# A change to a kernel

A Trainium2 kernel in raw Bass. Each change is traced through the code before it is run; then its result is given, and at the end why.

## The inputs

From the reference program:

~~~python
D_MODEL = 1024
BATCH = 1
SEQ = 256
DEPTH = 2
D_FF = 2816
HEAD_DIM_A = 64
N_HEADS_A = 8
N_KV_HEADS_A = 2
GROUP_A = N_HEADS_A // N_KV_HEADS_A
WINDOW = 128
BLOCK = 128
N_HEADS_B = 8
Q_LORA_RANK = 256
KV_LORA_RANK = 128
QK_NOPE_DIM = 64
QK_ROPE_DIM = 32
QK_DIM_B = QK_NOPE_DIM + QK_ROPE_DIM
V_DIM_B = 64
ROPE_BASE = 10000.0
WIDTH_A = N_HEADS_A * HEAD_DIM_A
WIDTH_B = N_HEADS_B * V_DIM_B
IN_SPLITS = (WIDTH_A, N_KV_HEADS_A * HEAD_DIM_A, N_KV_HEADS_A * HEAD_DIM_A,
             Q_LORA_RANK, KV_LORA_RANK, QK_ROPE_DIM, D_MODEL, D_MODEL)
IN_WIDTH = sum(IN_SPLITS)
IN_OFFSETS = tuple(int(o) for o in np.cumsum(IN_SPLITS)[:-1])
EPS = 1e-6
NEG = -1e30
kernel_name = "hybrid_swa_sink_mla_gated_macaron"
_drawn_inputs = setup_inputs
def setup_inputs(seed: int = 0) -> dict:
    key = jax.random.key(seed)
    ks = iter(jax.random.split(key, 32))
    L = DEPTH
    def w(shape, fan_in):
        return jax.random.normal(next(ks), shape, jnp.float32) * fan_in ** -0.5
    def gain(shape):
        return 1.0 + 0.02 * jax.random.normal(next(ks), shape, jnp.float32)
    x = jax.random.normal(next(ks), (BATCH, SEQ, D_MODEL), jnp.float32)
    start = jax.random.randint(next(ks), (BATCH, 1), 0, 4096, dtype=jnp.int32)
    positions = start + jnp.arange(SEQ, dtype=jnp.int32)[None, :]
    return {
        "x": x,
        "positions": positions,
        "ffn1_norm": gain((L, D_MODEL)),
        "ffn1_w_gate": w((L, D_MODEL, D_FF), D_MODEL),
        "ffn1_w_up": w((L, D_MODEL, D_FF), D_MODEL),
        "ffn1_w_down": w((L, D_FF, D_MODEL), D_FF),
        "mix_norm": gain((L, D_MODEL)),
        "w_in": w((L, D_MODEL, IN_WIDTH), D_MODEL),
        "swa_q_norm": gain((L, HEAD_DIM_A)),
        "swa_k_norm": gain((L, HEAD_DIM_A)),
        "swa_sinks": 0.5 * jax.random.normal(next(ks), (L, N_HEADS_A), jnp.float32),
        "mla_q_lora_norm": gain((L, Q_LORA_RANK)),
        "mla_w_uq": w((L, Q_LORA_RANK, N_HEADS_B * QK_DIM_B), Q_LORA_RANK),
        "mla_kv_lora_norm": gain((L, KV_LORA_RANK)),
        "mla_w_ukv": w((L, KV_LORA_RANK, N_HEADS_B * (QK_NOPE_DIM + V_DIM_B)), KV_LORA_RANK),
        "mla_q_norm": gain((L, QK_DIM_B)),
        "mla_k_norm": gain((L, QK_DIM_B)),
        "w_branch_a": w((L, WIDTH_A, D_MODEL), WIDTH_A),
        "w_branch_b": w((L, WIDTH_B, D_MODEL), WIDTH_B),
        "w_out": w((L, D_MODEL, D_MODEL), D_MODEL),
        "ffn2_norm": gain((L, D_MODEL)),
        "ffn2_w_gate": w((L, D_MODEL, D_FF), D_MODEL),
        "ffn2_w_up": w((L, D_MODEL, D_FF), D_MODEL),
        "ffn2_w_down": w((L, D_FF, D_MODEL), D_FF),
    }
def setup_inputs(seed=0):
    import zlib
    import numpy as np
    out = dict(_drawn_inputs(seed))
    spreads = {}
    factors = {'ffn1_norm': 4.458,
     'mix_norm': 6.258,
     'swa_q_norm': 8.0,
     'swa_k_norm': 8.0,
     'swa_sinks': 22.968,
     'mla_q_lora_norm': 8.0,
     'mla_kv_lora_norm': 8.0,
     'mla_q_norm': 8.0,
     'mla_k_norm': 8.0,
     'ffn2_norm': 5.159}
    for name, (base, spread) in spreads.items():
        noise = np.random.default_rng([zlib.crc32(name.encode()), seed]).standard_normal(out[name].shape)
        drawn = base * np.exp(spread * noise) if base else spread * noise
        out[name] = __import__('jax').numpy.asarray(drawn.astype(out[name].dtype))
    for name, factor in factors.items():
        out[name] = (out[name] * factor).astype(out[name].dtype)
    return out
~~~

## The kernel

This version passes the check below. Parts that the changes do not touch are left out, as marked.

~~~python
from contextlib import ExitStack
import numpy as np
import concourse.bass as bass
from concourse import mybir
F32 = mybir.dt.float32
F32R = mybir.dt.float32r
I32 = mybir.dt.int32
ALU = mybir.AluOpType
ACT = mybir.ActivationFunctionType
AX = mybir.AxisListType.X
P = 128
D_MODEL, SEQ, DEPTH, D_FF = 1024, 256, 2, 2816
TT = SEQ // P
KC = D_MODEL // P
HALF = 512
HA, DA, GA = 8, 64, 4
HB, NOPE, ROPE, VB = 8, 64, 32, 64
QKB = NOPE + ROPE
QRANK, KVRANK = 256, 128
EPS = 1e-6
NEG = -1e30
SCALE_A = DA ** -0.5
SCALE_B = float(np.float32(QKB ** -0.5))
FB = D_FF // P
GU_COLS = 2 * KC * P
DN_COLS = D_MODEL
PROJ_COLS = 512 + 128 + 128 + QRANK + KVRANK + ROPE
Q0, K0, V0, CQ0, CKV0, KR0 = 0, 512, 640, 768, 1024, 1152
UQ_COLS = HB * QKB
UKV_COLS = HB * (NOPE + VB)
MIX = ([("gate", 0)] + [("proj", k) for k in range(KC)] + [("gate", j) for j in range(1, 4)]
# ... lines 32 to 34 left out
UKV, UQ, GATE4, BRANCH, OUT = KC + 4, KC + 5, KC + 7, KC + 11, KC + 15
MIX_SLOTS = 3
MIX_COLS = {"proj": PROJ_COLS, "gate": GU_COLS, "uq": UQ_COLS, "ukv": UKV_COLS, "branch": GU_COLS, "out": GU_COLS}
MIX0 = FB
FFN2_0 = FB + len(MIX)
BLOCKS = 2 * FB + len(MIX)
def at_block(kind, j):
    return MIX0 + MIX.index((kind, j))
assert FB % 2 == 0 and len(MIX) % MIX_SLOTS == 0
GATE_BANK = ((0, 1), (2, 1), (3, 2), (3, 2))
BRANCH_BANK = (0, 1, 3, 2)
A_ORDER, A_BANK = (0, 4, 1, 5, 2, 6, 3, 7), (4, 5, 6, 7, 4, 5, 6, 7)
Q_BANK, K_BANK, K_ORDER = (4, 5, 6, 7), (0, 1, 3, 7), (3, 0, 1, 2)
X_BANK = (2, 3, 4, 6, 5, 7, 2, 3)
RS_BANK = 5
PROJ_GROUPS = ((0, 384), (384, 768), (768, PROJ_COLS))
PROJ_BANK = ((4, 5, 2), (6, 7, 3))
RS_STEPS = 2
A_GAIN = [SCALE_A * 2.0 ** (8.0 * (h + 1) / HA) for h in range(HA)]
TWO_PI = 2 * np.pi
TWO_PI_PARTS = (6.28125, float(np.float32(TWO_PI - 6.28125) // 2 ** -20 * 2 ** -20), 0.0)
TWO_PI_PARTS = TWO_PI_PARTS[:2] + (float(np.float32(TWO_PI - TWO_PI_PARTS[0] - TWO_PI_PARTS[1])),)
HALF_PI = float(np.float32(np.pi / 2))
PI_IN = 3.1415925
ROUND = 1.5 * 2.0 ** 23
TAB_STEPS = 7 + 2 * 11
V_STEPS = 18
SEGS = 3
class Signal:
    def __init__(self, sem, per_layer, first=0):
        self.sem, self.per_layer, self.first = sem, per_layer, first
    def at(self, layer, k):
        return layer * self.per_layer + (k + 1 + self.first)
def build(nc, x_in, pos_in, cols_in, rows_in, w_ffn, w_proj, w_gate, w_uq, w_ukv, w_branch, w_out,
          masks_in, freq_in, out):
    with ExitStack() as ctx:
        def sb(name, shape, dt=F32):
            return ctx.enter_context(nc.sbuf_tensor(name, shape, dt))
        def signal(name, per_layer, first=0):
            return Signal(ctx.enter_context(nc.semaphore(name)), per_layer, first)
# ... lines 75 to 91 left out
        proj = sb("proj", [P, TT, PROJ_COLS])
        sq = sb("sq", [P, TT * HB * QKB])
        qTA = sb("qTA", [P, 4, SEQ])
        kTA = sb("kTA", [P, SEQ])
        qkB_PT = sb("qkB_PT", [P, 2 * TT * HB * QKB])
        qB = qkB_PT[:, 0:TT * HB * QKB].rearrange("p (t n) -> p t n", t=TT)
        kB = qkB_PT[:, TT * HB * QKB:].rearrange("p (t n) -> p t n", t=TT)
        PT = qkB_PT[:, :].rearrange("p (h n) -> p h n", h=HB)
        qTB = sb("qTB", [QKB, HB, SEQ])
        kTB = sb("kTB", [QKB, HB, SEQ])
        S = sb("S", [P, HB, SEGS * P])
# ... lines 103 to 105 left out
        SG = sb("SG", [P, KC, HALF])
# ... lines 107 to 117 left out
        cols = sb("cols", [P, 7 + 3 * KC])
        rows = sb("rows", [P, 2 * ROPE + HA])
        cg = sb("cg", [P, 2, TT, ROPE])
        sg = sb("sg", [P, 2, TT, ROPE])
        krr = sb("krr", [P, TT, ROPE])
        krt = sb("krt", [P, 2, TT, ROPE])
# ... lines 124 to 133 left out
        ssQ, varQ, rsQ = small[:, 80:96], small[:, 96:112], small[:, 112:128]
        ssK, varK, rsK, ssR = small[:, 128:144], small[:, 144:160], small[:, 160:176], small[:, 176:178]
        top, ntop, den, sinkx = small[:, 202:218], small[:, 218:234], small[:, 234:250], small[:, 250:266]
# ... lines 137 to 142 left out
        ps = ctx.enter_context(nc.psum_tensor("ps", [P, 8, HALF], F32))
# ... lines 144 to 146 left out
        gu_used = signal("gu_used", BLOCKS, 2)
# ... lines 148 to 194 left out
        tanh_done = signal("tanh_done", KC)
# ... lines 196 to 207 left out
        q_scaled = signal("q_scaled", 1)
        a_T = signal("a_T", GA + 1)
        q_sq = signal("q_sq", 1)
        q_ss = signal("q_ss", 1)
        q_var = signal("q_var", 1)
        q_rs = signal("q_rs", 1)
        q_rot = signal("q_rot", 1)
# ... lines 215 to 219 left out
        b_ps = signal("b_ps", 8)
        bq_T = signal("bq_T", 4)
        bk_T = signal("bk_T", 4)
# ... lines 223 to 227 left out
        rden_done = signal("rden_done", 4)
        pn_done = signal("pn_done", 2 * HB)
        pt_ps = signal("pt_ps", 2 * HB)
        pt_act = signal("pt_act", HB)
        pt_dve = signal("pt_dve", HB)
        def pt_copied(l, br, h):
            sig = (pt_dve, pt_act)[h // 4]
            return sig.sem, sig.at(l, br * 4 + h % 4)
        ot_ps = signal("ot_ps", 4)
        ot_hi = signal("ot_hi", 4)
        ot_lo = signal("ot_lo", 4)
# ... lines 239 to 347 left out
            def then(ins):
                step[0] += 1
                ins.then_inc(tab.sem, 1)
                pool.wait_ge(tab.sem, step[0])
# ... lines 352 to 407 left out
        def _(act):
# ... lines 409 to 413 left out
            for l in range(DEPTH):
                def split_mix(k):
                    m, ncols = k % MIX_SLOTS, MIX_COLS[MIX[k][0]]
                    act.wait_ge(mix_in[m].sem, l * mix_in[m].per_layer + 16 * (k // MIX_SLOTS + 1))
                    if k < 2:
                        act.wait_ge(gu_used.sem, gu_used.at(l, MIX0 + k - 2))
                    elif k == 2:
                        act.wait_ge(d_used.sem, d_used.at(l, FB - 1))
                    else:
                        act.wait_ge(gu_used.sem, gu_used.at(l, MIX0 + k - MIX_SLOTS))
                    act.activation(mix_hi[m][:, 0:ncols], mix_raw[m][:, 0:ncols], ACT.Copy).then_inc(hi_gu.sem, 1)
# ... lines 425 to 578 left out
                act.wait_ge(gu_used.sem, gu_used.at(l, at_block("proj", KC - 1)))
# ... lines 580 to 583 left out
                def gate_tanh(c, t):
                    if t == 0:
                        act.wait_ge(gate_full.sem, gate_full.at(l, c))
                    else:
                        act.wait_ge(gu_used.sem, gu_used.at(l, at_block("gate", 2 * c + 1)))
                    act.activation(SG[:, 2 * c + t, :], ps[:, GATE_BANK[c][t], :], ACT.Tanh, scale=half_rs[:, t:t + 1])\
                       .then_inc(tanh_done.sem, 1)
# ... lines 591 to 624 left out
                def exps(br, heads):
                    for h in heads:
                        act.wait_ge(top_done.sem, top_done.at(l, 2 * br + h // 4))
                        for t, (a, b) in enumerate(((0, P), (P, SEGS * P))):
                            ins = act.activation(S[:, h, a:b], S[:, h, a:b], ACT.Exp, bias=ntop[:, 2 * h + t:2 * h + t + 1],
                                                 scale=(SCALE_A, SCALE_B)[br], accum_out=den[:, 2 * h + t:2 * h + t + 1])
                        ins.then_inc(p_done.sem, 1)
                exps(0, range(4))
                act.wait_ge(gu_used.sem, gu_used.at(l, at_block("uq", 1)))
                act.wait_ge(k_var.sem, k_var.at(l, 0))
                act.activation(sq[:, :].rearrange("p (b n) -> p b n", b=4), ps[:, 4:8, 0:HB * QKB // 2], ACT.Square)\
                   .then_inc(q_sq.sem, 1)
                split_mix(GATE4 + 2)
                def copy_pt(br):
                    for h in range(4, HB):
                        act.wait_ge(pt_ps.sem, pt_ps.at(l, br * HB + h))
                        act.activation(PT[:, h, :], ps[:, 4 + h % 4, 0:SEGS * P], ACT.Copy).then_inc(pt_act.sem, 1)
                def o_high(br):
                    for c in range(2):
                        act.wait_ge(ot_ps.sem, ot_ps.at(l, 2 * br + c))
                        act.activation(oTh[:, 4 * br + 2 * c:4 * br + 2 * c + 2, :].rearrange("p c n -> p (c n)"),
                                       ps[:, c, :], ACT.Copy).then_inc(ot_hi.sem, 1)
                def exp_sinks(half):
                    cells = slice(half * HB, (half + 1) * HB)
                    act.activation(esink[:, cells], sinkx[:, cells], ACT.Exp).then_inc(sink_out.sem, 1)
                exps(0, range(4, 6))
                gate_tanh(2, 0)
                exps(0, range(6, HB))
                exp_sinks(0)
                exp_sinks(1)
                gate_tanh(2, 1)
                split_mix(GATE4 + 3)
                split_mix(BRANCH)
                for f in range(4):
                    act.wait_ge(b_ps.sem, b_ps.at(l, f))
                    act.activation(qTB[:, 2 * f:2 * f + 2, :].rearrange("p h n -> p (h n)"), ps[0:QKB, Q_BANK[f], :],
                                   ACT.Copy, scale=cols[0:QKB, 5:6]).then_inc(bq_T.sem, 1)
                gate_tanh(3, 0)
                for i, f in enumerate(K_ORDER):
                    act.wait_ge(b_ps.sem, b_ps.at(l, 4 + i))
                    act.activation(kTB[:, 2 * f:2 * f + 2, :].rearrange("p h n -> p (h n)"), ps[0:QKB, K_BANK[f], :],
                                   ACT.Copy, scale=cols[0:QKB, 6:7]).then_inc(bk_T.sem, 1)
                copy_pt(0)
                split_mix(BRANCH + 1)
                o_high(0)
                exps(1, range(HB))
                gate_tanh(3, 1)
                split_mix(BRANCH + 2)
                split_mix(BRANCH + 3)
                copy_pt(1)
                o_high(1)
                split_mix(OUT)
                split_mix(OUT + 1)
# ... lines 678 to 693 left out
        def _(dve):
# ... lines 695 to 698 left out
            for l in range(DEPTH):
                def split_mix(k):
                    m, ncols = k % MIX_SLOTS, MIX_COLS[MIX[k][0]]
                    dve.wait_ge(hi_gu.sem, hi_gu.at(l, MIX0 + k))
                    dve.tensor_tensor(mix_lo[m][:, 0:ncols], mix_raw[m][:, 0:ncols], mix_hi[m][:, 0:ncols].bitcast(F32),
                                      ALU.subtract).then_inc(lo_gu.sem, 1)
# ... lines 705 to 874 left out
                def then(ins):
                    ins.then_inc(v.sem, 1)
                    dve.wait_ge(v.sem, v.at(l, chain[0]))
                    chain[0] += 1
# ... lines 879 to 921 left out
                                             op0=ALU.mult, op1=ALU.mult)
                    dve.tensor_tensor(sg[:, q, :, 16:32], trig[:, 1, :, :], low, ALU.mult)
                then(dve.tensor_scalar(sink8[:, :], rows[:, 2 * ROPE:], 1.0 / SCALE_A, None, ALU.mult))
                def scores(br, heads):
                    for i in heads:
                        dve.wait_ge(s_ps.sem, s_ps.at(l, br * HB + i))
                        h, bank = (A_ORDER[i], A_BANK[i]) if br == 0 else (i, 4 + i % 4)
                        added, slope, floor = ((negdist, 1.0 / A_GAIN[h], sink8[:, h:h + 1]), (maskB, 1.0, NEG))[br]
                        for t, (a, b) in enumerate(((0, P), (P, SEGS * P))):
                            cell = 2 * h + t
                            ins = dve.tensor_tensor_reduce(S[:, h, a:b], ps[:, bank, a:b], added[:, a:b], slope, floor, ALU.add,
                                                           ALU.max, top[:, cell:cell + 1])
                        ins.then_inc(s_sb.sem, 1)
# ... lines 935 to 950 left out
                def tops(br, half):
                    g = HB // 2
                    heads, cells = slice(half * g, (half + 1) * g), slice(half * g * TT, (half + 1) * g * TT)
                    dve.wait_ge(s_sb.sem, s_sb.at(l, br * HB + (HB if br == 0 else heads.stop) - 1))
                    ins = dve.tensor_scalar(ntop[:, cells], top[:, cells], -(SCALE_A, SCALE_B)[br], None, ALU.mult)
                    if br == 0:
                        then(ins)
                        ins = dve.tensor_tensor(sinkx[:, cells].rearrange("p (h t) -> p h t", t=TT),
                                                ntop[:, cells].rearrange("p (h t) -> p h t", t=TT),
                                                rows[:, 2 * ROPE + heads.start:2 * ROPE + heads.stop].unsqueeze(2)
                                                .to_broadcast([P, g, TT]), ALU.add)
                    ins.then_inc(top_done.sem, 1)
                scores(0, range(4, HB))
                tops(0, 0)
                tops(0, 1)
                split_mix(GATE4)
                kr = proj[:, :, KR0:PROJ_COLS]
                dve.tensor_tensor(krt[:, 0, :, :], kr, cg[:, 1, :, :], ALU.mult)
                dve.tensor_tensor(krt[:, 1, :, 0:16], kr[:, :, 16:32], sg[:, 1, :, 0:16], ALU.mult)
                then(dve.tensor_tensor(krt[:, 1, :, 16:32], kr[:, :, 0:16], sg[:, 1, :, 16:32], ALU.mult))
                then(dve.tensor_tensor(krr[:, :, :], krt[:, 0, :, :], krt[:, 1, :, :], ALU.add))
                then(dve.tensor_tensor(krt[:, 0, :, :], kr, kr, ALU.mult))
                then(dve.tensor_reduce(ssR, krt[:, 0, :, :], AX, ALU.add))
                dve.wait_ge(k_sq.sem, k_sq.at(l, 0))
                then(dve.tensor_reduce(ssK, sq[:, 0:2 * HALF].rearrange("p (h d) -> p h d", d=NOPE), AX, ALU.add))
                ssK2 = ssK.rearrange("p (t h) -> p t h", t=TT)
                then(dve.tensor_tensor(ssK2, ssK2, ssR.unsqueeze(2).to_broadcast([P, TT, HB]), ALU.add))
                dve.tensor_scalar(varK, ssK, 1.0 / QKB, EPS, ALU.mult, ALU.add).then_inc(k_var.sem, 1)
                split_mix(GATE4 + 1)
                dve.wait_ge(q_sq.sem, q_sq.at(l, 0))
                dve.tensor_reduce(ssQ, sq[:, :].rearrange("p (h d) -> p h d", d=QKB), AX, ALU.add).then_inc(q_ss.sem, 1)
                dve.wait_ge(q_ss.sem, q_ss.at(l, 0))
                dve.tensor_scalar(varQ, ssQ, 1.0 / QKB, EPS, ALU.mult, ALU.add).then_inc(q_var.sem, 1)
                split_mix(GATE4 + 2)
                dve.wait_ge(q_rs.sem, q_rs.at(l, 0))
                then(dve.tensor_tensor(qB.rearrange("p t (b h d) -> p (t b) h d", b=2, d=QKB),
                                       ps[:, 4:8, 0:HB * QKB // 2].rearrange("p b (h d) -> p b h d", d=QKB),
                                       rsQ.rearrange("p (b h) -> p b h", b=4).unsqueeze(3).to_broadcast([P, 4, 4, QKB]),
                                       ALU.mult))
                qh = qB.rearrange("p t (h d) -> p t h d", d=QKB)
                rot = [sq[:, i * 512:(i + 1) * 512].rearrange("p (t h d) -> p t h d", t=TT, h=HB) for i in range(2)]
                for t in range(TT):
                    dve.tensor_tensor(rot[0][:, t], qh[:, t, :, NOPE:], cg[:, 0, t, :].unsqueeze(1).to_broadcast([P, HB, ROPE]),
                                      ALU.mult)
                    dve.tensor_tensor(rot[1][:, t, :, 0:16], qh[:, t, :, NOPE + 16:],
                                      sg[:, 0, t, 0:16].unsqueeze(1).to_broadcast([P, HB, 16]), ALU.mult)
                    ins = dve.tensor_tensor(rot[1][:, t, :, 16:32], qh[:, t, :, NOPE:NOPE + 16],
                                            sg[:, 0, t, 16:32].unsqueeze(1).to_broadcast([P, HB, 16]), ALU.mult)
                then(ins)
                dve.tensor_tensor(qh[:, :, :, NOPE:], rot[0], rot[1], ALU.add).then_inc(q_rot.sem, 1)
                split_mix(GATE4 + 3)
                dve.wait_ge(k_rs.sem, k_rs.at(l, 0))
                kh = kB.rearrange("p t (h d) -> p t h d", d=QKB)
                rk = rsK.rearrange("p (t h) -> p t h", t=TT).unsqueeze(3)
                dve.tensor_tensor(kh[:, :, :, 0:NOPE], ps[:, 0:2, :].rearrange("p t (h d) -> p t h d", d=NOPE),
                                  rk.to_broadcast([P, TT, HB, NOPE]), ALU.mult)
                dve.tensor_tensor(kh[:, :, :, NOPE:], krr[:, :, :].unsqueeze(2).to_broadcast([P, TT, HB, ROPE]),
                                  rk.to_broadcast([P, TT, HB, ROPE]), ALU.mult).then_inc(k_norm.sem, 1)
                def copy_pt(br):
                    for h in range(4):
                        dve.wait_ge(pt_ps.sem, pt_ps.at(l, br * HB + h))
                        dve.tensor_copy(PT[:, h, :], ps[:, 4 + h % 4, 0:SEGS * P]).then_inc(pt_dve.sem, 1)
                def o_low(br):
                    for c in range(2):
                        dve.wait_ge(ot_hi.sem, ot_hi.at(l, 2 * br + c))
                        part = slice(4 * br + 2 * c, 4 * br + 2 * c + 2)
                        dve.tensor_tensor(oTl[:, part, :].rearrange("p c n -> p (c n)"), ps[:, c, :],
                                          oTh[:, part, :].rearrange("p c n -> p (c n)").bitcast(F32),
                                          ALU.subtract).then_inc(ot_lo.sem, 1)
# ... lines 1020 to 1024 left out
                def gate_a(p):
                    branch_ready(0, p)
                    dve.wait_ge(tanh_done.sem, tanh_done.at(l, p))
                    dve.scalar_tensor_tensor(out=SG[:, p, :], in0=SG[:, p, :], scalar=1.0, in1=ps[:, BRANCH_BANK[p], :],
                                             op0=ALU.add, op1=ALU.mult).then_inc(gated_a.sem, 1)
                def merge_b(p):
                    branch_ready(1, p)
                    m = SG[:, 4 + p, :]
                    dve.scalar_tensor_tensor(out=m, in0=m, scalar=1.0, in1=ps[:, BRANCH_BANK[p], :],
                                             op0=ALU.add, op1=ALU.mult).then_inc(gated_b.sem, 1)
                    dve.wait_ge(gated_b.sem, gated_b.at(l, p))
                    dve.tensor_tensor(m, m, SG[:, p, :], ALU.add).then_inc(merged.sem, 1)
                def merge_low(j):
                    dve.wait_ge(m_hi.sem, m_hi.at(l, j))
                    dve.tensor_tensor(hTl[:, 2 * j:2 * j + 2, :], ps[:, BRANCH_BANK[j], :].rearrange("p (c n) -> p c n", c=2),
                                      hTh[:, 2 * j:2 * j + 2, :].bitcast(F32), ALU.subtract).then_inc(m_lo.sem, 1)
                normalise(0, 0)
                normalise(0, 1)
                copy_pt(0)
                split_mix(BRANCH)
                scores(1, range(4))
                tops(1, 0)
                scores(1, range(4, HB))
                tops(1, 1)
                o_low(0)
                split_mix(BRANCH + 1)
                normalise(1, 0)
                gate_a(0)
                gate_a(1)
                normalise(1, 1)
                copy_pt(1)
                split_mix(BRANCH + 2)
                gate_a(2)
                o_low(1)
                gate_a(3)
                split_mix(BRANCH + 3)
                merge_b(0)
                merge_b(1)
                split_mix(OUT)
# ... lines 1064 to 1086 left out
        def _(pe):
            def mm(dst, w, m, start, stop):
                return pe.matmul(dst, w, m, start=start, stop=stop, skip_group_check=True)
            def act_by_weight(dst, ah, al, wh, wl, start, stop):
                mm(dst, ah, wh, start, False)
                mm(dst, ah, wl, False, False)
                return mm(dst, al, wh, False, stop)
            def keep_warm(n):
                for _ in range(n):
                    pe.matmul(ps[:, 1, 0:P], kTA[:, 0:P], kTA[:, 0:P], start=True, stop=True, skip_group_check=True)
            pe.wait_ge(warm_set.sem, 1)
            keep_warm(20)
            pe.wait_ge(ident_in.sem, 16)
            for l in range(DEPTH):
                def columns_start():
# ... lines 1102 to 1125 left out
                def block_ready(o):
                    pe.wait_ge(lo_gu.sem, lo_gu.at(l, o))
                    return mix_hi[(o - MIX0) % MIX_SLOTS], mix_lo[(o - MIX0) % MIX_SLOTS]
# ... lines 1129 to 1320 left out
                def scores_b(heads):
                    for h in heads:
                        if h >= 4:
                            pe.wait_ge(s_sb.sem, s_sb.at(l, HB + h - 4))
                        else:
                            pe.wait_ge(*pt_copied(l, 0, h + 4))
                            if h == 0:
                                pe.wait_ge(bk_T.sem, bk_T.at(l, 3))
                        q, k = qTB[:, h, :], kTB[:, h, :]
                        mm(ps[:, 4 + h % 4, 0:P], q[:, 0:P], k[:, 0:P], True, True)
                        mm(ps[:, 4 + h % 4, P:SEGS * P], q[:, P:SEQ], k, True, True).then_inc(s_ps.sem, 1)
# ... lines 1332 to 1335 left out
                for t in range(TT):
                    for h, bank in enumerate(((0, 3), (1, 2))[t]):
                        if bank == 0:
                            pe.wait_ge(tanh_done.sem, tanh_done.at(l, 0))
                        elif bank == 1:
                            pe.wait_ge(tanh_done.sem, tanh_done.at(l, 3))
                        ins = act_by_weight(ps[:, bank, :], oTh[:, 2, t * P:(t + 1) * P], oTl[:, 2, t * P:(t + 1) * P],
                                            hi[:, h * HALF:(h + 1) * HALF], lo[:, h * HALF:(h + 1) * HALF],
                                            True, True)
                ins.then_inc(gu_used.sem, 1)
                scores_a(2)
                scores_a(3)
                half = HB * QKB // 2
                for c in range(2):
                    hi, lo = block_ready(at_block("uq", c))
                    for t in range(TT):
                        for h in range(2):
                            if c == 0:
                                pe.wait_ge(s_sb.sem, s_sb.at(l, 4 + 2 * t + h))
                            ins = act_by_weight(ps[:, 4 + 2 * t + h, 0:half], oTh[:, c, t * P:(t + 1) * P],
                                                oTl[:, c, t * P:(t + 1) * P], hi[:, h * half:(h + 1) * half],
                                                lo[:, h * half:(h + 1) * half], c == 0, c == 1)
                    ins.then_inc(gu_used.sem, 1)
                gates(4)
                gates(5)
                def transpose_p(br, heads):
                    for h in heads:
                        pe.wait_ge(pn_done.sem, pn_done.at(l, br * HB + h))
                        if h >= 4:
                            pe.wait_ge(*pt_copied(l, br, h - 4))
                        elif br == 0:
                            if h == 3:
                                pe.wait_ge(bk_T.sem, bk_T.at(l, K_ORDER.index(3)))
                            pe.wait_ge(bq_T.sem, bq_T.at(l, h))
                        else:
                            pe.wait_ge(s_sb.sem, s_sb.at(l, HB + h + 4))
                        for s in range(SEGS):
                            ins = pe.transpose(ps[:, 4 + h % 4, s * P:(s + 1) * P], S[:, h, s * P:(s + 1) * P], ident[:, :])
                        ins.then_inc(pt_ps.sem, 1)
                def values(br):
                    for p in range(4):
                        heads = (2 * p, 2 * p + 1)
                        if br == 1:
                            pe.wait_ge(gated_a.sem, gated_a.at(l, p // 2))
                        elif p == 0:
                            pe.wait_ge(bk_T.sem, bk_T.at(l, K_ORDER.index(1)))
                        for h in heads:
                            pe.wait_ge(*pt_copied(l, br, h))
                        for i in range(TT):
# ... lines 1385 to 1390 left out
                                ins = mm(dst, val, PT[:, h, 2 * i * P:(2 + i) * P], i == 0, i == 1)
                        if p % 2:
                            ins.then_inc(ot_ps.sem, 1)
                gates(6)
                def transpose_group(src, bank, f):
                    for h in (2 * f, 2 * f + 1):
                        for t in range(TT):
                            ins = pe.transpose(ps[0:QKB, bank, (h % 2) * SEQ + t * P:(h % 2) * SEQ + (t + 1) * P],
                                               src[:, t, h * QKB:(h + 1) * QKB], ident[:, :])
                    ins.then_inc(b_ps.sem, 1)
                def transpose_q():
                    pe.wait_ge(q_rot.sem, q_rot.at(l, 0))
                    for f in range(4):
                        transpose_group(qB, Q_BANK[f], f)
                def transpose_k():
                    pe.wait_ge(k_norm.sem, k_norm.at(l, 0))
                    for f in K_ORDER:
                        if K_BANK[f] == 7:
                            pe.wait_ge(bq_T.sem, bq_T.at(l, 3))
                        elif K_BANK[f] == 3:
                            pe.wait_ge(tanh_done.sem, tanh_done.at(l, 6))
                        transpose_group(kB, K_BANK[f], f)
                def branches(br, p):
                    h, t = divmod(p, 2)
                    hi, lo = block_ready(MIX0 + BRANCH + 2 * br + h)
                    for c in range(4):
                        if p == 0 and c % 2 == 0:
                            pe.wait_ge(ot_lo.sem, ot_lo.at(l, 2 * br + c // 2))
                        ins = act_by_weight(ps[:, BRANCH_BANK[p], :], oTh[:, 4 * br + c, t * P:(t + 1) * P],
                                            oTl[:, 4 * br + c, t * P:(t + 1) * P], hi[:, c * HALF:(c + 1) * HALF],
                                            lo[:, c * HALF:(c + 1) * HALF], c == 0, c == 3)
                    ins.then_inc((br_ps, gu_used)[t].sem, 1)
# ... lines 1423 to 1428 left out
                                ins = pe.transpose(ps[:, BRANCH_BANK[j], c * SEQ + t * P:c * SEQ + (t + 1) * P],
                                                   SG[:, 4 + 2 * h + t, a:a + P], ident[:, :])
                        ins.then_inc(m_ps.sem, 1)
                transpose_q()
                gates(7, (0,))
                transpose_k()
                transpose_p(0, range(HB))
                values(0)
                scores_b(range(HB))
                gates(7, (1,))
                branches(0, 0)
                branches(0, 1)
                branches(0, 2)
                transpose_p(1, range(HB))
                values(1)
                pe.wait_ge(tanh_done.sem, tanh_done.at(l, 7))
                branches(0, 3)
                branches(1, 0)
# ... lines 1447 to 1468 left out
def kernel(**inputs):
# ... lines 1470 to 1483 left out
    gates = w_in[:, :, PROJ_COLS:]
# ... lines 1485 to 1497 left out
    arrays = {
# ... lines 1499 to 1514 left out
        "inv_freq": np.tile((10000.0 ** (-np.arange(16, dtype=f32) / f32(16))).astype(f32), (P, 1)),
# ... lines 1516 to 1518 left out
    args = [nc.dram_tensor(f"in_{k}", v.shape, mybir.dt.from_np(v.dtype), kind="ExternalInput").ap() for k, v in arrays.items()]
    args.append(nc.dram_tensor("out", (1, SEQ, D_MODEL), F32, kind="ExternalOutput").ap())
# ... lines 1521 to 1523 left out
~~~

## The check

Each version is built for the chip and then run in the instruction-level simulator with its race detector on. The run must end, and the outputs must be finite and agree with the reference within bounds. A version can fail by a data race, a semaphore race, a deadlock, NaN or inf, wrong values, a read of memory that it has not written, or a refusal by the build. The simulator fills memory that was never written with NaN and refuses most reads of bytes that still belong to an earlier tile.

## Change 1, to the kernel above

~~~diff
--- before.py
+++ after.py
@@ -44,7 +44,7 @@
 GATE_BANK = ((0, 1), (2, 1), (3, 2), (3, 2))
 BRANCH_BANK = (0, 1, 3, 2)
 A_ORDER, A_BANK = (0, 4, 1, 5, 2, 6, 3, 7), (4, 5, 6, 7, 4, 5, 6, 7)
-Q_BANK, K_BANK, K_ORDER = (4, 5, 6, 7), (0, 1, 3, 7), (3, 0, 1, 2)
+QK_BANK = (4, 5, 6, 7)
 X_BANK = (2, 3, 4, 6, 5, 7, 2, 3)
 RS_BANK = 5
 PROJ_GROUPS = ((0, 384), (384, 768), (768, PROJ_COLS))
@@ -58,7 +58,7 @@
 PI_IN = 3.1415925
 ROUND = 1.5 * 2.0 ** 23
 TAB_STEPS = 7 + 2 * 11
-V_STEPS = 18
+V_STEPS = 17
 SEGS = 3
 class Signal:
     def __init__(self, sem, per_layer, first=0):
@@ -95,6 +95,7 @@
         kTA = sb("kTA", [P, SEQ])
         qkB_PT = sb("qkB_PT", [P, 2 * TT * HB * QKB])
         qB = qkB_PT[:, 0:TT * HB * QKB].rearrange("p (t n) -> p t n", t=TT)
+        kB_rows = qkB_PT[:, TT * HB * QKB:]
         kB = qkB_PT[:, TT * HB * QKB:].rearrange("p (t n) -> p t n", t=TT)
         PT = qkB_PT[:, :].rearrange("p (h n) -> p h n", h=HB)
         qTB = sb("qTB", [QKB, HB, SEQ])
@@ -208,6 +209,7 @@
         q_scaled = signal("q_scaled", 1)
         a_T = signal("a_T", GA + 1)
         q_sq = signal("q_sq", 1)
+        q_copied = signal("q_copied", 1)
         q_ss = signal("q_ss", 1)
         q_var = signal("q_var", 1)
         q_rs = signal("q_rs", 1)
@@ -228,11 +230,12 @@
         rden_done = signal("rden_done", 4)
         pn_done = signal("pn_done", 2 * HB)
         pt_ps = signal("pt_ps", 2 * HB)
-        pt_act = signal("pt_act", HB)
-        pt_dve = signal("pt_dve", HB)
+        pt_act = signal("pt_act", HB + HB // 2)
+        pt_dve = signal("pt_dve", HB // 2)
         def pt_copied(l, br, h):
-            sig = (pt_dve, pt_act)[h // 4]
-            return sig.sem, sig.at(l, br * 4 + h % 4)
+            if br == 0 or h < 4:
+                return pt_act.sem, pt_act.at(l, br * HB + h)
+            return pt_dve.sem, pt_dve.at(l, h - 4)
         ot_ps = signal("ot_ps", 4)
         ot_hi = signal("ot_hi", 4)
         ot_lo = signal("ot_lo", 4)
@@ -626,17 +629,20 @@
                     for h in heads:
                         act.wait_ge(top_done.sem, top_done.at(l, 2 * br + h // 4))
                         for t, (a, b) in enumerate(((0, P), (P, SEGS * P))):
-                            ins = act.activation(S[:, h, a:b], S[:, h, a:b], ACT.Exp, bias=ntop[:, 2 * h + t:2 * h + t + 1],
-                                                 scale=(SCALE_A, SCALE_B)[br], accum_out=den[:, 2 * h + t:2 * h + t + 1])
+                            cell = 2 * h + t
+                            scale = SCALE_A if br == 0 else rsQ[:, t * HB + h:t * HB + h + 1]
+                            ins = act.activation(S[:, h, a:b], S[:, h, a:b], ACT.Exp, bias=ntop[:, cell:cell + 1],
+                                                 scale=scale, accum_out=den[:, cell:cell + 1])
                         ins.then_inc(p_done.sem, 1)
-                exps(0, range(4))
                 act.wait_ge(gu_used.sem, gu_used.at(l, at_block("uq", 1)))
+                q_rows = ps[:, 4:8, 0:HB * QKB // 2].rearrange("p b (h d) -> p b h d", d=QKB)
+                act.activation(qB.rearrange("p t (b h d) -> p (t b) h d", b=2, d=QKB)[:, :, :, 0:NOPE],
+                               q_rows[:, :, :, 0:NOPE], ACT.Copy).then_inc(q_copied.sem, 1)
                 act.wait_ge(k_var.sem, k_var.at(l, 0))
                 act.activation(sq[:, :].rearrange("p (b n) -> p b n", b=4), ps[:, 4:8, 0:HB * QKB // 2], ACT.Square)\
                    .then_inc(q_sq.sem, 1)
-                split_mix(GATE4 + 2)
-                def copy_pt(br):
-                    for h in range(4, HB):
+                def copy_pt(br, heads):
+                    for h in heads:
                         act.wait_ge(pt_ps.sem, pt_ps.at(l, br * HB + h))
                         act.activation(PT[:, h, :], ps[:, 4 + h % 4, 0:SEGS * P], ACT.Copy).then_inc(pt_act.sem, 1)
                 def o_high(br):
@@ -647,31 +653,36 @@
                 def exp_sinks(half):
                     cells = slice(half * HB, (half + 1) * HB)
                     act.activation(esink[:, cells], sinkx[:, cells], ACT.Exp).then_inc(sink_out.sem, 1)
+                exps(0, range(4))
+                split_mix(GATE4 + 2)
+                exp_sinks(0)
+                exp_sinks(1)
+                for f in range(4):
+                    act.wait_ge(b_ps.sem, b_ps.at(l, f))
+                    act.activation(qTB[:, 2 * f:2 * f + 2, :].rearrange("p h n -> p (h n)"), ps[0:QKB, QK_BANK[f], :],
+                                   ACT.Copy, scale=cols[0:QKB, 5:6]).then_inc(bq_T.sem, 1)
                 exps(0, range(4, 6))
                 gate_tanh(2, 0)
+                split_mix(GATE4 + 3)
+                gate_tanh(2, 1)
                 exps(0, range(6, HB))
-                exp_sinks(0)
-                exp_sinks(1)
-                gate_tanh(2, 1)
-                split_mix(GATE4 + 3)
+                for f in range(4):
+                    act.wait_ge(b_ps.sem, b_ps.at(l, 4 + f))
+                    act.activation(kTB[:, 2 * f:2 * f + 2, :].rearrange("p h n -> p (h n)"), ps[0:QKB, QK_BANK[f], :],
+                                   ACT.Copy, scale=cols[0:QKB, 6:7]).then_inc(bk_T.sem, 1)
+                copy_pt(0, range(4))
                 split_mix(BRANCH)
-                for f in range(4):
-                    act.wait_ge(b_ps.sem, b_ps.at(l, f))
-                    act.activation(qTB[:, 2 * f:2 * f + 2, :].rearrange("p h n -> p (h n)"), ps[0:QKB, Q_BANK[f], :],
-                                   ACT.Copy, scale=cols[0:QKB, 5:6]).then_inc(bq_T.sem, 1)
                 gate_tanh(3, 0)
-                for i, f in enumerate(K_ORDER):
-                    act.wait_ge(b_ps.sem, b_ps.at(l, 4 + i))
-                    act.activation(kTB[:, 2 * f:2 * f + 2, :].rearrange("p h n -> p (h n)"), ps[0:QKB, K_BANK[f], :],
-                                   ACT.Copy, scale=cols[0:QKB, 6:7]).then_inc(bk_T.sem, 1)
-                copy_pt(0)
+                copy_pt(0, range(4, HB))
                 split_mix(BRANCH + 1)
+                gate_tanh(3, 1)
+                act.wait_ge(q_rs.sem, q_rs.at(l, 0))
+                exps(1, range(2))
                 o_high(0)
-                exps(1, range(HB))
-                gate_tanh(3, 1)
+                exps(1, range(2, HB))
                 split_mix(BRANCH + 2)
+                copy_pt(1, range(4))
                 split_mix(BRANCH + 3)
-                copy_pt(1)
                 o_high(1)
                 split_mix(OUT)
                 split_mix(OUT + 1)
@@ -922,6 +933,13 @@
                                              op0=ALU.mult, op1=ALU.mult)
                     dve.tensor_tensor(sg[:, q, :, 16:32], trig[:, 1, :, :], low, ALU.mult)
                 then(dve.tensor_scalar(sink8[:, :], rows[:, 2 * ROPE:], 1.0 / SCALE_A, None, ALU.mult))
+                kr = proj[:, :, KR0:PROJ_COLS]
+                dve.tensor_tensor(krt[:, 0, :, :], kr, cg[:, 1, :, :], ALU.mult)
+                dve.tensor_tensor(krt[:, 1, :, 0:16], kr[:, :, 16:32], sg[:, 1, :, 0:16], ALU.mult)
+                then(dve.tensor_tensor(krt[:, 1, :, 16:32], kr[:, :, 0:16], sg[:, 1, :, 16:32], ALU.mult))
+                then(dve.tensor_tensor(krr[:, :, :], krt[:, 0, :, :], krt[:, 1, :, :], ALU.add))
+                then(dve.tensor_tensor(krt[:, 0, :, :], kr, kr, ALU.mult))
+                then(dve.tensor_reduce(ssR, krt[:, 0, :, :], AX, ALU.add))
                 def scores(br, heads):
                     for i in heads:
                         dve.wait_ge(s_ps.sem, s_ps.at(l, br * HB + i))
@@ -952,62 +970,57 @@
                     g = HB // 2
                     heads, cells = slice(half * g, (half + 1) * g), slice(half * g * TT, (half + 1) * g * TT)
                     dve.wait_ge(s_sb.sem, s_sb.at(l, br * HB + (HB if br == 0 else heads.stop) - 1))
-                    ins = dve.tensor_scalar(ntop[:, cells], top[:, cells], -(SCALE_A, SCALE_B)[br], None, ALU.mult)
-                    if br == 0:
-                        then(ins)
+                    if br == 1:
+                        ins = dve.scalar_tensor_tensor(out=ntop[:, cells].rearrange("p (h t) -> p h t", t=TT),
+                                                       in0=top[:, cells].rearrange("p (h t) -> p h t", t=TT), scalar=-1.0,
+                                                       in1=rsQ.rearrange("p (t h) -> p h t", t=TT)[:, heads, :],
+                                                       op0=ALU.mult, op1=ALU.mult)
+                    else:
+                        then(dve.tensor_scalar(ntop[:, cells], top[:, cells], -SCALE_A, None, ALU.mult))
                         ins = dve.tensor_tensor(sinkx[:, cells].rearrange("p (h t) -> p h t", t=TT),
                                                 ntop[:, cells].rearrange("p (h t) -> p h t", t=TT),
                                                 rows[:, 2 * ROPE + heads.start:2 * ROPE + heads.stop].unsqueeze(2)
                                                 .to_broadcast([P, g, TT]), ALU.add)
                     ins.then_inc(top_done.sem, 1)
                 scores(0, range(4, HB))
+                split_mix(GATE4)
                 tops(0, 0)
                 tops(0, 1)
-                split_mix(GATE4)
-                kr = proj[:, :, KR0:PROJ_COLS]
-                dve.tensor_tensor(krt[:, 0, :, :], kr, cg[:, 1, :, :], ALU.mult)
-                dve.tensor_tensor(krt[:, 1, :, 0:16], kr[:, :, 16:32], sg[:, 1, :, 0:16], ALU.mult)
-                then(dve.tensor_tensor(krt[:, 1, :, 16:32], kr[:, :, 0:16], sg[:, 1, :, 16:32], ALU.mult))
-                then(dve.tensor_tensor(krr[:, :, :], krt[:, 0, :, :], krt[:, 1, :, :], ALU.add))
-                then(dve.tensor_tensor(krt[:, 0, :, :], kr, kr, ALU.mult))
-                then(dve.tensor_reduce(ssR, krt[:, 0, :, :], AX, ALU.add))
                 dve.wait_ge(k_sq.sem, k_sq.at(l, 0))
                 then(dve.tensor_reduce(ssK, sq[:, 0:2 * HALF].rearrange("p (h d) -> p h d", d=NOPE), AX, ALU.add))
                 ssK2 = ssK.rearrange("p (t h) -> p t h", t=TT)
                 then(dve.tensor_tensor(ssK2, ssK2, ssR.unsqueeze(2).to_broadcast([P, TT, HB]), ALU.add))
                 dve.tensor_scalar(varK, ssK, 1.0 / QKB, EPS, ALU.mult, ALU.add).then_inc(k_var.sem, 1)
+                dve.wait_ge(gu_used.sem, gu_used.at(l, at_block("uq", 1)))
+                qh = qB.rearrange("p t (h d) -> p t h d", d=QKB)
+                rot = [kB_rows[:, i * HALF:(i + 1) * HALF].rearrange("p (t b h d) -> p t b h d", t=TT, b=2, d=ROPE)
+                       for i in range(2)]
+                for t in range(TT):
+                    q_rope = ps[:, 4 + 2 * t:6 + 2 * t, 0:HB * QKB // 2].rearrange("p b (h d) -> p b h d", d=QKB)[:, :, :, NOPE:]
+                    every = lambda vec: vec.unsqueeze(1).unsqueeze(1).to_broadcast([P, 2, HB // 2, vec.shape[1]])
+                    dve.tensor_tensor(rot[0][:, t], q_rope, every(cg[:, 0, t, :]), ALU.mult)
+                    dve.tensor_tensor(rot[1][:, t, :, :, 0:16], q_rope[:, :, :, 16:32], every(sg[:, 0, t, 0:16]), ALU.mult)
+                    ins = dve.tensor_tensor(rot[1][:, t, :, :, 16:32], q_rope[:, :, :, 0:16], every(sg[:, 0, t, 16:32]), ALU.mult)
+                then(ins)
+                r0, r1 = (kB_rows[:, i * HALF:(i + 1) * HALF].rearrange("p (t h d) -> p t h d", t=TT, d=ROPE) for i in range(2))
+                dve.tensor_tensor(qh[:, :, :, NOPE:], r0, r1, ALU.add).then_inc(q_rot.sem, 1)
                 split_mix(GATE4 + 1)
-                dve.wait_ge(q_sq.sem, q_sq.at(l, 0))
-                dve.tensor_reduce(ssQ, sq[:, :].rearrange("p (h d) -> p h d", d=QKB), AX, ALU.add).then_inc(q_ss.sem, 1)
-                dve.wait_ge(q_ss.sem, q_ss.at(l, 0))
-                dve.tensor_scalar(varQ, ssQ, 1.0 / QKB, EPS, ALU.mult, ALU.add).then_inc(q_var.sem, 1)
-                split_mix(GATE4 + 2)
-                dve.wait_ge(q_rs.sem, q_rs.at(l, 0))
-                then(dve.tensor_tensor(qB.rearrange("p t (b h d) -> p (t b) h d", b=2, d=QKB),
-                                       ps[:, 4:8, 0:HB * QKB // 2].rearrange("p b (h d) -> p b h d", d=QKB),
-                                       rsQ.rearrange("p (b h) -> p b h", b=4).unsqueeze(3).to_broadcast([P, 4, 4, QKB]),
-                                       ALU.mult))
-                qh = qB.rearrange("p t (h d) -> p t h d", d=QKB)
-                rot = [sq[:, i * 512:(i + 1) * 512].rearrange("p (t h d) -> p t h d", t=TT, h=HB) for i in range(2)]
-                for t in range(TT):
-                    dve.tensor_tensor(rot[0][:, t], qh[:, t, :, NOPE:], cg[:, 0, t, :].unsqueeze(1).to_broadcast([P, HB, ROPE]),
-                                      ALU.mult)
-                    dve.tensor_tensor(rot[1][:, t, :, 0:16], qh[:, t, :, NOPE + 16:],
-                                      sg[:, 0, t, 0:16].unsqueeze(1).to_broadcast([P, HB, 16]), ALU.mult)
-                    ins = dve.tensor_tensor(rot[1][:, t, :, 16:32], qh[:, t, :, NOPE:NOPE + 16],
-                                            sg[:, 0, t, 16:32].unsqueeze(1).to_broadcast([P, HB, 16]), ALU.mult)
-                then(ins)
-                dve.tensor_tensor(qh[:, :, :, NOPE:], rot[0], rot[1], ALU.add).then_inc(q_rot.sem, 1)
-                split_mix(GATE4 + 3)
                 dve.wait_ge(k_rs.sem, k_rs.at(l, 0))
+                dve.wait_ge(q_rot.sem, q_rot.at(l, 0))
                 kh = kB.rearrange("p t (h d) -> p t h d", d=QKB)
                 rk = rsK.rearrange("p (t h) -> p t h", t=TT).unsqueeze(3)
                 dve.tensor_tensor(kh[:, :, :, 0:NOPE], ps[:, 0:2, :].rearrange("p t (h d) -> p t h d", d=NOPE),
                                   rk.to_broadcast([P, TT, HB, NOPE]), ALU.mult)
                 dve.tensor_tensor(kh[:, :, :, NOPE:], krr[:, :, :].unsqueeze(2).to_broadcast([P, TT, HB, ROPE]),
                                   rk.to_broadcast([P, TT, HB, ROPE]), ALU.mult).then_inc(k_norm.sem, 1)
+                split_mix(GATE4 + 2)
+                dve.wait_ge(q_sq.sem, q_sq.at(l, 0))
+                dve.tensor_reduce(ssQ, sq[:, :].rearrange("p (h d) -> p h d", d=QKB), AX, ALU.add).then_inc(q_ss.sem, 1)
+                dve.wait_ge(q_ss.sem, q_ss.at(l, 0))
+                dve.tensor_scalar(varQ, ssQ, 1.0 / QKB / SCALE_B ** 2, EPS / SCALE_B ** 2, ALU.mult, ALU.add)\
+                   .then_inc(q_var.sem, 1)
                 def copy_pt(br):
-                    for h in range(4):
+                    for h in range(4, HB):
                         dve.wait_ge(pt_ps.sem, pt_ps.at(l, br * HB + h))
                         dve.tensor_copy(PT[:, h, :], ps[:, 4 + h % 4, 0:SEGS * P]).then_inc(pt_dve.sem, 1)
                 def o_low(br):
@@ -1039,25 +1052,27 @@
                     dve.tensor_tensor(hTl[:, 2 * j:2 * j + 2, :], ps[:, BRANCH_BANK[j], :].rearrange("p (c n) -> p c n", c=2),
                                       hTh[:, 2 * j:2 * j + 2, :].bitcast(F32), ALU.subtract).then_inc(m_lo.sem, 1)
                 normalise(0, 0)
+                split_mix(GATE4 + 3)
                 normalise(0, 1)
-                copy_pt(0)
                 split_mix(BRANCH)
                 scores(1, range(4))
+                dve.wait_ge(q_rs.sem, q_rs.at(l, 0))
                 tops(1, 0)
-                scores(1, range(4, HB))
+                split_mix(BRANCH + 1)
+                scores(1, range(4, 6))
+                o_low(0)
+                scores(1, range(6, HB))
                 tops(1, 1)
-                o_low(0)
-                split_mix(BRANCH + 1)
                 normalise(1, 0)
                 gate_a(0)
                 gate_a(1)
                 normalise(1, 1)
+                split_mix(BRANCH + 2)
                 copy_pt(1)
-                split_mix(BRANCH + 2)
                 gate_a(2)
+                split_mix(BRANCH + 3)
                 o_low(1)
                 gate_a(3)
-                split_mix(BRANCH + 3)
                 merge_b(0)
                 merge_b(1)
                 split_mix(OUT)
@@ -1095,7 +1110,7 @@
                 for _ in range(n):
                     pe.matmul(ps[:, 1, 0:P], kTA[:, 0:P], kTA[:, 0:P], start=True, stop=True, skip_group_check=True)
             pe.wait_ge(warm_set.sem, 1)
-            keep_warm(20)
+            keep_warm(12)
             pe.wait_ge(ident_in.sem, 16)
             for l in range(DEPTH):
                 def columns_start():
@@ -1324,8 +1339,6 @@
                             pe.wait_ge(s_sb.sem, s_sb.at(l, HB + h - 4))
                         else:
                             pe.wait_ge(*pt_copied(l, 0, h + 4))
-                            if h == 0:
-                                pe.wait_ge(bk_T.sem, bk_T.at(l, 3))
                         q, k = qTB[:, h, :], kTB[:, h, :]
                         mm(ps[:, 4 + h % 4, 0:P], q[:, 0:P], k[:, 0:P], True, True)
                         mm(ps[:, 4 + h % 4, P:SEGS * P], q[:, P:SEQ], k, True, True).then_inc(s_ps.sem, 1)
@@ -1342,9 +1355,9 @@
                         ins = act_by_weight(ps[:, bank, :], oTh[:, 2, t * P:(t + 1) * P], oTl[:, 2, t * P:(t + 1) * P],
                                             hi[:, h * HALF:(h + 1) * HALF], lo[:, h * HALF:(h + 1) * HALF],
                                             True, True)
-                ins.then_inc(gu_used.sem, 1)
-                scores_a(2)
-                scores_a(3)
+                    if t == 1:
+                        ins.then_inc(gu_used.sem, 1)
+                    scores_a(2 + t)
                 half = HB * QKB // 2
                 for c in range(2):
                     hi, lo = block_ready(at_block("uq", c))
@@ -1356,17 +1369,13 @@
                                                 oTl[:, c, t * P:(t + 1) * P], hi[:, h * half:(h + 1) * half],
                                                 lo[:, h * half:(h + 1) * half], c == 0, c == 1)
                     ins.then_inc(gu_used.sem, 1)
-                gates(4)
-                gates(5)
                 def transpose_p(br, heads):
                     for h in heads:
                         pe.wait_ge(pn_done.sem, pn_done.at(l, br * HB + h))
                         if h >= 4:
                             pe.wait_ge(*pt_copied(l, br, h - 4))
                         elif br == 0:
-                            if h == 3:
-                                pe.wait_ge(bk_T.sem, bk_T.at(l, K_ORDER.index(3)))
-                            pe.wait_ge(bq_T.sem, bq_T.at(l, h))
+                            pe.wait_ge(bk_T.sem, bk_T.at(l, h))
                         else:
                             pe.wait_ge(s_sb.sem, s_sb.at(l, HB + h + 4))
                         for s in range(SEGS):
@@ -1377,8 +1386,6 @@
                         heads = (2 * p, 2 * p + 1)
                         if br == 1:
                             pe.wait_ge(gated_a.sem, gated_a.at(l, p // 2))
-                        elif p == 0:
-                            pe.wait_ge(bk_T.sem, bk_T.at(l, K_ORDER.index(1)))
                         for h in heads:
                             pe.wait_ge(*pt_copied(l, br, h))
                         for i in range(TT):
@@ -1391,7 +1398,6 @@
                                 ins = mm(dst, val, PT[:, h, 2 * i * P:(2 + i) * P], i == 0, i == 1)
                         if p % 2:
                             ins.then_inc(ot_ps.sem, 1)
-                gates(6)
                 def transpose_group(src, bank, f):
                     for h in (2 * f, 2 * f + 1):
                         for t in range(TT):
@@ -1399,17 +1405,16 @@
                                                src[:, t, h * QKB:(h + 1) * QKB], ident[:, :])
                     ins.then_inc(b_ps.sem, 1)
                 def transpose_q():
+                    pe.wait_ge(q_sq.sem, q_sq.at(l, 0))
+                    pe.wait_ge(q_copied.sem, q_copied.at(l, 0))
                     pe.wait_ge(q_rot.sem, q_rot.at(l, 0))
                     for f in range(4):
-                        transpose_group(qB, Q_BANK[f], f)
+                        transpose_group(qB, QK_BANK[f], f)
                 def transpose_k():
                     pe.wait_ge(k_norm.sem, k_norm.at(l, 0))
-                    for f in K_ORDER:
-                        if K_BANK[f] == 7:
-                            pe.wait_ge(bq_T.sem, bq_T.at(l, 3))
-                        elif K_BANK[f] == 3:
-                            pe.wait_ge(tanh_done.sem, tanh_done.at(l, 6))
-                        transpose_group(kB, K_BANK[f], f)
+                    for f in range(4):
+                        pe.wait_ge(bq_T.sem, bq_T.at(l, f))
+                        transpose_group(kB, QK_BANK[f], f)
                 def branches(br, p):
                     h, t = divmod(p, 2)
                     hi, lo = block_ready(MIX0 + BRANCH + 2 * br + h)
@@ -1429,17 +1434,24 @@
                                 ins = pe.transpose(ps[:, BRANCH_BANK[j], c * SEQ + t * P:c * SEQ + (t + 1) * P],
                                                    SG[:, 4 + 2 * h + t, a:a + P], ident[:, :])
                         ins.then_inc(m_ps.sem, 1)
+                gates(4)
                 transpose_q()
+                gates(5)
+                transpose_k()
+                gates(6)
+                transpose_p(0, range(4))
                 gates(7, (0,))
-                transpose_k()
-                transpose_p(0, range(HB))
+                transpose_p(0, range(4, HB))
+                gates(7, (1,))
+                scores_b(range(4))
                 values(0)
-                scores_b(range(HB))
-                gates(7, (1,))
+                scores_b(range(4, HB))
                 branches(0, 0)
                 branches(0, 1)
+                transpose_p(1, range(4))
+                pe.wait_ge(tanh_done.sem, tanh_done.at(l, 6))
                 branches(0, 2)
-                transpose_p(1, range(HB))
+                transpose_p(1, range(4, HB))
                 values(1)
                 pe.wait_ge(tanh_done.sem, tanh_done.at(l, 7))
                 branches(0, 3)
~~~

### Trace

1. Hunks in order.
 - Constants: `QK_BANK = (4,5,6,7)` replaces `Q_BANK`, `K_BANK` and `K_ORDER`. `V_STEPS` goes from 18 to 17.
 - `kB_rows` names the second half of `qkB_PT`. The semaphore `q_copied` is added.
 - `pt_act` becomes 12 per layer and `pt_dve` 4; `pt_copied` is remapped.
 - ScalarE: `exps` takes a per-row `rsQ` scale in branch 1, raw q rows are copied to `qB`, and the queue is reordered.
 - VectorE: the rotary key work moves earlier, `tops(1)` uses `rsQ`, q rotation reads PSUM banks 4-7, and `varQ` is divided by `SCALE_B ** 2`. Splits, scores and copies are reordered.
 - TensorE: `keep_warm(12)`, `scores_a(2 + t)` inside the ukv loop, changed waits, and a new order of gates, transposes, scores and values.

2. `V_STEPS`: the removed `then` is the one around the normalised `qB` write. The four rotary-key `then`s only move, rotation keeps one, and `tops(0, ...)` keeps one per half. 18 - 1 = 17, which agrees.

3. Semaphore values of `pt_copied`. Branch 0 heads 0..7 map to `pt_act` indices 0..7, and branch 1 heads 0..3 to 8..11. ScalarE issues `copy_pt(0, range(4))`, `copy_pt(0, range(4, HB))`, `copy_pt(1, range(4))`: 12 increments in that order. VectorE issues only `copy_pt(1)` for heads 4..7: 4 increments. Layer 1 starts at 12 and 4. Counts close.

4. Shapes. `kB_rows` has 2*8*96 = 1536 columns; rot uses 2*512 = 1024. `(t b h d)` with t=2, b=2, d=32 gives h=4, and `r0` views the same 512 as t=2, h=8, d=32: the same order. `q_rope` is [128, 2, 4, 32], and `every` broadcasts a [128, 32] or [128, 16] vector to match. Three free dimensions; one PSUM input each. The `qB` nope copy is [128, 4, 4, 64] on both sides. Legal.

5. Is `kB_rows` free when rot is written? It aliases `PT` heads 4..7 of the previous layer, read by `values(1)`. VectorE waits `gu_used.at(l, at_block("uq", 1))`, later on TensorE, whose matmuls complete in program order by the Trainium skill's TensorE page. ScalarE's `qB` copy has the same wait. The rot reads finish before `kB` overwrites them: `dve.wait_ge(q_rot.sem, q_rot.at(l, 0))`.

6. Does `exp_sinks(1)` outrun its input? It now follows `exps(0, range(4))`, which waits only for `top_done` index 0, while `sinkx` cells 8..15 come from `tops(0, 1)`. ScalarE has however waited for `k_var`, incremented by a VectorE instruction after both `tops`. VectorE is strict FIFO, and several `then` waits lie between, so the value has landed. That wait closes it.

7. Arithmetic. `qB` now holds unnormalised q, with rotation linear. ssQ rows come out in order t*8+h, and the scale picks `rsQ[:, t*HB + h]`, matching queries t*128+p on the partitions. Dividing both the variance factor and EPS by `SCALE_B ** 2` gives rsQ = SCALE_B / rms, provided the left-out inverse root takes `varQ` as it did. The bias is -top*rsQ, and rsQ > 0 keeps the maximum. Masked cells near -1e30 times rsQ still exponentiate to 0. Both readers wait: `act.wait_ge(q_rs.sem, ...)` before `exps(1, range(2))`, and VectorE before `tops(1, 0)`.

8. Banks 4-7. uq ends at `gu_used`. `transpose_q` waits for `q_sq`, `q_copied` and `q_rot`, covering every reader. `transpose_k` f waits `bq_T` f; `transpose_p(0, h)` waits `bk_T` h for h<4, then `pt_copied(l, 0, h - 4)`. `scores_b(h)` waits for the copy of head h+4, then `s_sb` for h>=4. By then `bk_T` index 3 has been waited for, which replaces the removed line.

9. Banks 0-3. Key transposes no longer use 0, 1 or 3. `values(0)` has its last bank 0-1 reader behind `k_norm`. `branches(0, 2)` in bank 3 gains the wait on `tanh_done` index 6; `branches(0, 3)` in bank 2 keeps index 7. ScalarE's order (2,0), (2,1), (3,0), (3,1) gives indices 4..7. The inner waits of `gates` are left out.

10. One access does overlap: after `k_var` and uq1, ScalarE's Square and perhaps its Copy read banks 4-7 while VectorE's rotation reads them. Nothing orders the two until `transpose_q`. The Trainium skill's PSUM page says two engines reading one bank and quadrant together collide on the chip. No value is written there meanwhile, so it is not a read-write race. Whether the checker counts read against read is not shown, so this stays open.

11. Deadlock, run by hand.
 - GATE4's low half precedes `tops`, so `gates(4)` and `transpose_q` proceed; `q_rot` needs uq1 and, earlier on VectorE, `k_sq`.
 - `split_mix(GATE4 + 1)` on VectorE precedes k_norm; its ScalarE half is in left-out lines and needs only uq 0.
 - ScalarE's GATE4+2 needs uq 1, and GATE4+3 needs gate 4. `gate_tanh(2, 0)` needs `gates(5)`, already supplied.
 - `transpose_k`, the `kTB` copies, `gates(6)`, `normalise(0, 0)`, `transpose_p(0, range(4))` and `copy_pt(0, range(4))` follow. `gates(7, (0,))` needs GATE4+3 low, after `normalise(0, 0)`.
 - `exps(1, range(2))` needs `tops(1, 0)`, which needs `scores_b(range(4))`, issued before `values(0)`. `o_low(0)` needs `o_high(0)`, placed after those two heads. `scores(1, range(6, HB))` then frees `tops(1, 1)` and the remaining exps.
 - `values(1)` waits `gated_a` 0 and 1, issued before `copy_pt(1)`. `gate_a(2)` needs `branches(0, 2)`, earlier on TensorE. No cycle appears.

12. Remaining overwrites. `den` for branch 1 is written after `top_done` index 2, behind `normalise(0, 1)` on VectorE. Branch 1 `PT` writes follow transposes issued after `values(0)`. Heads 0..3 overwrite `qB` only after `b_ps` showed it read. `sq` is rewritten after `k_var`. The moved rotary reads of `proj` need a writer in left-out lines; `cg`/`sg` are behind the `sink8` wait.

13. No certain fault was found. The riskiest new access is the q rotation into `kB_rows`, closed by the uq1 wait before and the `q_rot` wait after. The remaining doubt is the unordered read pair on banks 4-7, which would be B if reads count against reads. The forecast is a pass.

Verdict before the run: it passes the check (chance of passing: 75 in 100).

### Result

The version failed with a data race.

~~~text
PsumBankConflict: PSUM bank conflict (core 0): DVE READ(ps) and the earlier Activation READ(ps) both use PSUM bank 4, partitions 0-31, and nothing orders them: the earlier instruction is Activation instruction #207 and engine DVE is only synchronized with Activation instructions through #204.
Prior Instruction I-817 : ACT Activation wait:S[gu_used]>=39 out=[dt.float32@qkB_PT_set:[[3072, 128], [96, 16], [1, 64]]] in=[dt.float32@ps_set+2048:[[4096, 128], [512, 4], [96, 4], [1, 64]], 0, 1, 0] func=ActivationFunctionType.Copy  update:S[q_copied]++1
Current Instruction I-1960 : DVE TensorTensor wait:S[gu_used]>=39 out=[dt.float32@qkB_PT_set+1536:[[3072, 128], [1, 256]]] in=[dt.float32@ps_set+2112:[[4096, 128], [512, 2], [96, 4], [1, 32]], dt.float32@cg_set:[[128, 128], [0, 2], [0, 4], [1, 32]]] op=AluOpType.mult 
~~~

## Trying a fix

Step 10 found it. Activation #207 (I-817) is the Copy that updates `q_copied`; DVE I-1960 is the first rotation product. Both read bank 4 after `gu_used` 39, with DVE synchronized only through #204. The rotation can be made to follow both ScalarE readers by waiting for `q_copied` and `q_sq`.

~~~diff
--- before.py
+++ after.py
@@ -993,4 +993,6 @@
                 dve.tensor_scalar(varK, ssK, 1.0 / QKB, EPS, ALU.mult, ALU.add).then_inc(k_var.sem, 1)
                 dve.wait_ge(gu_used.sem, gu_used.at(l, at_block("uq", 1)))
+                dve.wait_ge(q_copied.sem, q_copied.at(l, 0))
+                dve.wait_ge(q_sq.sem, q_sq.at(l, 0))
                 qh = qB.rearrange("p t (h d) -> p t h d", d=QKB)
                 rot = [kB_rows[:, i * HALF:(i + 1) * HALF].rearrange("p (t b h d) -> p t b h d", t=TT, b=2, d=ROPE)
~~~

The waits put the Copy and the Square before every rotation read. No cycle arises: ScalarE needs only uq 1 and `k_var`, and VectorE increments `k_var` before the new waits. No semaphore count changes. Later readers of banks 4-7 follow `q_rot` through TensorE, and the key reads of banks 0-1 do not meet these. The remaining risk is a second fault, most likely in a left-out line, hidden by this stop. Chance of passing: 84 in 100.

The patched version passed the check.

The pass confirms that ordering the rotation after both ScalarE readers removes the conflict and that no second fault appears in the check; the patched version was not run on a chip. The patch cures the fault. It gives up the overlap of the rotation with the Copy and the Square. No run tested either wait alone, and the later `q_sq` wait before `ssQ` is now redundant. The opposite order, with ScalarE waiting for `q_rot` ahead of its Copy, would also separate the reads; it was not run.

## Why change 1 failed

The rule that decides the case is on the Trainium skill's PSUM page: two engines may not access one bank and quadrant at once, reads against reads included. Before the change, VectorE read the q rows in banks 4 to 7 only after `q_rs`, behind its own `q_sq` wait, and the rotation read SBUF.

A chip would be exposed too: the page measured ScalarE-read with VectorE-read raising `PSUM_COLLISION`, with mostly wrong data, when the streams overlap.

On a chip. No chip run of this kernel is shown (not run).

The trace in hindsight. Step 10 found the exact pair and then left it as a doubt: "Whether the checker counts read against read is not shown, so this stays open." The chip rule that the step itself cites counts reads against reads. The listed check names a race detector, so an unordered pair that breaks a chip rule called for a wait rather than a forecast of a pass. "No value is written there meanwhile, so it is not a read-write race" applied the rule for bytes where the rule is per bank and quadrant. Two identical `gu_used` waits, printed, settled it.

The Copy is the access reported; the Square was a second reader that nothing ordered against the rotation. Step 8 is right that the waits in `transpose_q` cover every reader before TensorE overwrites the banks, but those waits do not order the two readers against each other. Step 5 checked only the SBUF side of the rotation, and step 13 ranked that above the bank reads.

To carry over. When a change moves an operand from SBUF to PSUM or moves a PSUM access in time, list the accesses of the other engines to the same bank and quadrant, and check that each is ordered before or after it, directly or through another engine, even if both only read. A shared wait on the producing matmul does not order them.
